# A change to a kernel

A Trainium2 kernel in raw Bass. Each change is traced through the code before it is run; then its result is given, and at the end why.

## The inputs

From the reference program:

~~~python
D_MODEL = 1024
BATCH = 1
SEQ = 512
DEPTH = 2
DEC_BATCH = 8
DEC_SEQ = 8
PAST_LEN = 256
PAGE_SIZE = 128
HEAD_DIM = 64
N_MOBA_HEADS = 4
N_SWA_HEADS = 4
SWA_GROUPS = ((128, 1), (512, 4), (2048, 16))
N_SWA_GROUPS = len(SWA_GROUPS)
N_ATTN_HEADS = N_MOBA_HEADS + N_SWA_GROUPS * N_SWA_HEADS
ATTN_IN = 3 * N_ATTN_HEADS * HEAD_DIM
ATTN_OUT = (N_MOBA_HEADS + N_SWA_HEADS) * HEAD_DIM
MOBA_BLOCK = 256
MOBA_TOPK = 3
Q_BLOCK = 128
ROPE_THETA = 10000.0
GLA_HEADS = 4
GLA_DK = D_MODEL // 2 // GLA_HEADS
GLA_DV = D_MODEL // GLA_HEADS
GLA_RANK = 16
GLA_TAU = 16.0
GLA_CHUNK = 64
GLA_IN = 2 * GLA_HEADS * GLA_DK + 2 * GLA_HEADS * GLA_DV
D_FF = 2816
CONV_W = 3
N_EVEN = (DEPTH + 1) // 2
N_ODD = DEPTH // 2
DN_ALPHA = (2.0 * DEPTH) ** 0.25
DN_BETA = (8.0 * DEPTH) ** -0.25
LN_EPS = 1e-5
RMS_EPS = 1e-6
kernel_name = "moba_dilated_gla_convffn_deepnorm_step"
~~~

The reference program's inputs, by name, type and shape:

~~~text
x_prompt: float32 [1, 512, 1024]
x_sample: float32 [8, 8, 1024]
cache_moba_kv: float32 [1, 20, 128, 2, 4, 64]
state_swa0_kv: float32 [1, 8, 128, 2, 4, 64]
state_swa1_kv: float32 [1, 8, 256, 2, 4, 64]
state_swa2_kv: float32 [1, 8, 256, 2, 4, 64]
state_gla: float32 [1, 8, 4, 128, 256]
state_ffn_conv: float32 [2, 8, 2, 5632]
page_table: int32 [8, 2]
attn_w_in: float32 [1, 1024, 3072]
attn_w_out: float32 [1, 512, 1024]
gla_w_in: float32 [1, 1024, 3072]
gla_w_a1: float32 [1, 1024, 16]
gla_w_a2: float32 [1, 16, 512]
gla_b_a: float32 [1, 512]
gla_norm_g: float32 [1, 256]
gla_w_out: float32 [1, 1024, 1024]
ln_mix_g: float32 [2, 1024]
ln_mix_b: float32 [2, 1024]
ffn_w_up: float32 [2, 1024, 5632]
ffn_conv_w: float32 [2, 3, 5632]
ffn_conv_b: float32 [2, 5632]
ffn_w_down: float32 [2, 2816, 1024]
ln_ffn_g: float32 [2, 1024]
ln_ffn_b: float32 [2, 1024]
~~~

## The kernel

This version passes the check below. Parts that the changes do not touch are left out, as marked.

~~~python
from contextlib import ExitStack
import concourse.bass as bass
from concourse import mybir
F32 = mybir.dt.float32
F32R = mybir.dt.float32r
I32 = mybir.dt.int32
U8 = mybir.dt.uint8
ALU = mybir.AluOpType
ACT = mybir.ActivationFunctionType
AXX = mybir.AxisListType.X
P = 128
D = 1024
KD = D // P
NP = 512
SEQS, T_NEW = 8, 8
NS = SEQS * T_NEW
NT = NP + NS
TILES = [(0, P), (P, P), (2 * P, P), (3 * P, P), (NP, NS)]
NTILE = len(TILES)
PQ = NP // P
HALF = 512
SPLIT = NT // 2
PRE = NP - SPLIT
HD = 64
PAGE = 128
DFF = 2816
NJ = DFF // P
DOWN_GROUPS = [(k0, min(4, NJ - k0)) for k0 in range(0, NJ, 4)]
SIDE = 2 * SEQS + 4
UP_RUNS = [(1, 0), (0, 0), (1, 1), (0, 1)]
TAIL = 2 + 2 * SEQS
ALPHA = (2.0 * 2) ** 0.25
LN_EPS = 1e-5
RMS_EPS = 1e-6
ATT_SCALE = HD ** -0.5
GH, GK, GV = 4, 128, 256
NLEV = 7
TAU = 16.0
LOWEST = -3.0e38
GROUP_PAST = [256, 128, 256, 256]
GROUP_KEPT = [256, 128, 256, 128]
GROUP_BLOCKS = [n_ // P for n_ in GROUP_KEPT]
GROUP_AT = [0, 320, 512, 832]
SCORE_COLS = 1024
S_COLS = 1152
CACHE_BLOCK = [0, 2, 3, 5]
NBLK = 6
KEPT, PERIOD = 8, 16
KEY_BLOCKS = [(GROUP_AT[g_] + GROUP_KEPT[g_], NS, g_, None) for g_ in range(4)]
# ... lines 50 to 56 stand in the diff
         + [("gla_qk", c, 4) for c in range(4)] + [("gla_a1", 0, 2)] + [("gla_vr", c, NTILE) for c in range(8)]
         + [("gla_out", c, NTILE) for c in range(4)]
         + [("up1", j, 4) for j in range(NJ)] + [("down1", c, NTILE) for c in range(2 * len(DOWN_GROUPS))])
UNIT_NO = {(k, c): n for n, (k, c, _) in enumerate(UNITS)}
STEPS_BEFORE = [sum(s for _, _, s in UNITS[:n]) for n in range(len(UNITS) + 1)]
LOADS = 2
def steps_at(kind, c, t):
    return STEPS_BEFORE[UNIT_NO[(kind, c)]] + t + 1
PAIR = [(0, 0), (0, 1), (1, 0), (0, 2), (1, 1), (0, 3), (1, 2), (0, 4), (1, 3), (1, 4)]
NORM_UNITS = []
for k_, n_ in (("attn_out", 2), ("down0", 2 * len(DOWN_GROUPS)), ("gla_out", 4), ("down1", 2 * len(DOWN_GROUPS))):
    NORM_UNITS.append([UNIT_NO[(k_, c_)] for c_ in range(n_)])
PAIRED = {units_[-2] for units_ in NORM_UNITS}
TURN_STEPS = (-6, -4, -2)
def freed(n):
    return STEPS_BEFORE[n] + PAIR.index((0, NTILE - 1)) + 1 if n in PAIRED else STEPS_BEFORE[n + 1]
def norm_steps(stage):
    m = len(NORM_UNITS[stage])
    return [(c, t) for c in range(m - 2) for t in range(NTILE)] + [(m - 2 + a, t) for a, t in PAIR]
def norm_sums(stage):
    per_half = len(NORM_UNITS[stage]) // 2
    return [(c // per_half, t) for c, t in norm_steps(stage) if c % per_half == per_half - 1]
def unit_width(n):
    kind, c, _ = UNITS[n]
    if kind in ("down0", "down1"):
        return DOWN_GROUPS[c % len(DOWN_GROUPS)][1] * HALF
    return KD * P if kind == "gla_a1" else UNIT
LEV_WITH_SAMPLE = [l < 3 or l == NLEV for l in range(NLEV + 1)]
LEV_BEFORE = [sum(1 + w for w in LEV_WITH_SAMPLE[:l]) for l in range(NLEV + 2)]
LEV_ALL = LEV_BEFORE[-1]
LEV_FIRST = 6
HEAD_STEPS = PQ + SEQS
def levels_done(m):
    h, l = divmod(m, NLEV + 1)
    return h * LEV_ALL + LEV_BEFORE[l + 1]
def decayed_of(m):
    h, l = divmod(m, NLEV + 1)
    return None if l == NLEV else h * NLEV + l
LEVEL_STEPS = GH * (NLEV + 1)
KEYS_AT = [(h_ + 1) * (NLEV + 1) for h_ in range(GH)]
LAST_ENDS_AT = LEVEL_STEPS - 5
def pieces_of(t, g):
    return g != 1 or t >= PQ - 1
ROPED = 3
K_STORES, stores_ = [], [0] * ROPED
for r_ in range(4 * NTILE):
    c_, t_ = divmod(r_, NTILE)
    stores_[r_ % ROPED] += 16 * sum(pieces_of(t_, 2 * (c_ - 2) + half_) for half_ in range(2)) if c_ >= 2 else 0
    K_STORES.append(stores_[r_ % ROPED])
V_STORES = 16 * sum(pieces_of(t_, g_) for t_ in range(NTILE) for g_ in range(4))
# ... lines 107 to 112 left out
def build_program(nc, io):
    with ExitStack() as ctx:
# ... lines 115 to 121 left out
        SLOT = NT + NS
# ... lines 123 to 134 left out
        arena = at_place("arena", [P, 25168], 27904)
        attn_side = at_place("attn_side", [P, 4 * SLOT], 5120 + 4 * SLOT)
        attn_side2 = at_place("attn_side2", [P, 4 * SLOT], 10240 + 4 * SLOT)
        gla_side = at_place("gla_side", [P, 2 * KD * SLOT], 5120)
        v_cache_reg = at_place("v_cache_reg", [P, 4 * UNIT], 19456)
        ps = ctx.enter_context(nc.psum_tensor("ps", [P, 8, HALF], F32))
        TURN = (5, 6)
        x_tok = x_reg[:, :].rearrange("p (t c) -> p t c", t=NTILE)
        xTh = xh_reg[:, :].rearrange("p (k n) -> p k n", k=KD)
        xTl = xl_reg[:, :].rearrange("p (k n) -> p k n", k=KD)
        def cut(region, at, n):
            return region[:, at:at + n]
        gb = cut(arena, 21560, 2 * D).rearrange("p (a c) -> p a c", a=2)
        v_tok = cut(arena, 0, 5120).rearrange("p (t c) -> p t c", t=NTILE)
        qkT = cut(arena, 5120, 16 * NT).rearrange("p (c n) -> p c n", c=16)
        masks = cut(arena, 14336, 1792)
        MASK_AT = [0, 512, 768, 1280]
        s_buf = cut(arena, 16128, 3584).rearrange("p (b c) -> p b c", b=2)
        pair_scores = [s_buf, raw[:, :, 0:1792]]
        values_of = [region.rearrange("p (b c) -> p b c", b=NBLK) for region in
                     [cut(v_cache_reg, s * NBLK * 256, NBLK * 256) for s in range(4)]
                     + [cut(arena, at, NBLK * 256) for at in (2560, 1024, 14336, 18176)]]
        def score_at(qi, g):
            width = (qi + 1) * P
            return [0, 512, 512 + min(width, 256), 512 + min(width, 256) + width][g]
        small = cut(arena, 19712, 216)
        mx = small[:, 0:64].rearrange("p (n g) -> p n g", g=4)
        mb = small[:, 64:96].rearrange("p (n g) -> p n g", g=2)
        nm = small[:, 96:128].rearrange("p (n g) -> p n g", g=2)
        den = small[:, 128:160].rearrange("p (n g) -> p n g", g=2)
        rden = small[:, 160:192].rearrange("p (n g) -> p n g", g=2)
        smx = small[:, 192:200].rearrange("p (n g) -> p n g", g=4)
        smb = small[:, 200:204].rearrange("p (n g) -> p n g", g=2)
        snm = small[:, 204:208].rearrange("p (n g) -> p n g", g=2)
        sden = small[:, 208:212].rearrange("p (n g) -> p n g", g=2)
        srd = small[:, 212:216].rearrange("p (n g) -> p n g", g=2)
        rope_a = cut(arena, 16128, 512)
        rope_b = cut(arena, 16640, 512)
        roped_buf = cut(arena, 17152, 1536).rearrange("p (b c) -> p b c", b=3)
        cos_t = cut(arena, 18688, 320).rearrange("p (t c) -> p t c", t=NTILE)
        sin_t = cut(arena, 19008, 320).rearrange("p (t c) -> p t c", t=NTILE)
        key_places = {step: region.rearrange("p (s b c) -> p s b c", s=4, b=GROUP_BLOCKS[step[1]]) for step, region in (
            ((0, 0), cut(x_reg, 0, 2048)), ((0, 2), cut(x_reg, 2048, 2048)), ((0, 1), cut(x_reg, 4096, 1024)),
            ((0, 3), cut(arena, 22016, 1024)), ((1, 0), cut(v_cache_reg, 4 * NBLK * 256, 2048)),
            ((1, 1), cut(x_reg, 0, 1024)), ((1, 3), cut(x_reg, 1024, 1024)), ((1, 2), cut(x_reg, 2048, 2048)))}
        def sample_pT(tile, i):
            return qkT[:, 3 * tile + i // 4, i % 4 * P:i % 4 * P + P]
# ... lines 182 to 190 stand in the diff
        o_pair = cut(attn_side2, 14 * P + 256, 256)
        qz_reg = cut(arena, 19968, 2048)
        qz = qz_reg.rearrange("p (c s h q) -> p c s h q", c=8, s=SEQS, h=4)
        hT = cut(arena, 0, NJ * NT).rearrange("p (j n) -> p j n", j=NJ)
        side = cut(arena, 12672, 2 * DFF)
        feat = cut(arena, 18304, 2 * NJ * SIDE).rearrange("p (v j r) -> p v j r", v=2, j=NJ)
        ext = cut(arena, 19184, 4 * 514).rearrange("p (u v n) -> p u v n", u=2, v=2)
        ext_s = cut(arena, 21240, 320).rearrange("p (u v s n) -> p u v s n", u=2, v=2, s=SEQS)
        conv_y = cut(arena, 21560, 4 * NT).rearrange("p (u v n) -> p u v n", u=2, v=2)
        fj = cut(arena, 23864, 2 * 2 * SIDE).rearrange("p (u v r) -> p u v r", u=2, v=2)
        tl = cut(arena, 23944, 4 * TAIL).rearrange("p (u v r) -> p u v r", u=2, v=2)
        g_v = cut(arena, 0, 5120).rearrange("p (t c) -> p t c", t=NTILE)
        g_r = cut(arena, 5120, 5120).rearrange("p (t c) -> p t c", t=NTILE)
        g_q = cut(arena, 10240, GH * NT).rearrange("p (h n) -> p h n", h=GH)
        g_k = cut(arena, 12544, GH * NT).rearrange("p (h n) -> p h n", h=GH)
        g_b = cut(arena, 14848, GH * NT).rearrange("p (h n) -> p h n", h=GH)
        g_tmp = cut(arena, 21560, GH * NT)
        lev_e = cut(arena, 17152, 2 * NT).rearrange("p (b n) -> p b n", b=2)
        att = [cut(arena, at, NT) for at in (18304, 18880, 20064, 20640)]
        from_start = cut(arena, 24592, NT)
        to_end = cut(arena, 24016, NT)
        ends = cut(arena, 21216, GH * (PQ + SEQS)).rearrange("p (h n) -> p h n", h=GH)
        lev_q = cut(arena, 21560, 2 * NT).rearrange("p (b n) -> p b n", b=2)
        lev_k = cut(arena, 22712, 2 * NT).rearrange("p (b n) -> p b n", b=2)
        g_mask = cut(arena, 19456, (NLEV + 1) * P // 4).bitcast(U8).rearrange("p (l c) -> p l c", l=NLEV + 1)
        mask_words = cut(arena, 17152, (NLEV + 1) * P).bitcast(I32).rearrange("p (l c) -> p l c", l=NLEV + 1)
        g_small = cut(arena, 19712, 64)
        g_ss = g_small[:, 0:20].rearrange("p (t h) -> p t h", t=NTILE)
        g_rs = g_small[:, 20:40].rearrange("p (t h) -> p t h", t=NTILE)
        g_ba = g_small[:, 40:44]
        g_norm = cut(arena, 19776, GV)
        seq_of_row = cut(arena, 20032, SEQS)[0:NS, :]
        g_reset = cut(arena, 20064, NT)
        g_a2 = cut(arena, 20640, 512)
        g_t1 = cut(arena, 18304, NT)
        def pair_of(at, n):
            return [cut(gla_side, at + i * n, n) for i in range(2)]
        def keys_of(h):
            return g_k[:, h, 0:NP].rearrange("p (c d) -> p c d", c=PQ)
        def sample_keys_of(h):
            return g_b[0:NS, h, 0:P]
        QZ = SEQS * 32 + 32
        qz_places = pair_of(2560, QZ)
        g_qz = [x[:, 0:SEQS * 32].rearrange("p (s n) -> p s n", s=SEQS) for x in qz_places]
        g_qz_own = [[x[:, a * P:a * P + 160].rearrange("p (s n) -> p s n", s=4)[:, :, 0:T_NEW] for a in range(2)] for x in qz_places]
        g_kz = [x.rearrange("p (s n) -> p s n", s=4) for x in pair_of(3136, 4 * P)]
        squares = cut(gla_side, 4160, GV)
# ... lines 238 to 257 left out
        turned = sem("turned")
        turned_out = sem("turned_out")
# ... lines 260 to 268 left out
        s_read = sem("s_read")
# ... lines 270 to 279 left out
        k_cached = {step: sem(f"k_cached{step[0]}{step[1]}") for step in KEY_STEPS}
        v_cached = [sem(f"v_cached{i}") for i in range(2)]
        smask_loaded = sem("smask_loaded")
        sc_done = sem("sc_done")
# ... lines 284 to 348 left out
        PAIRS = 2 * PQ
        PAIR_BATCH = [UP0 + sum(2 * P_BATCH[query_tile(m)] for m in range(n)) for n in range(PAIRS + 1)]
        BATCH_BEFORE_SAMPLE = PAIR_BATCH[PAIRS]
        KEYS_TURNED = {step: BATCH_BEFORE_SAMPLE + sum(2 * GROUP_BLOCKS[g] for _, g in KEY_STEPS[:i + 1])
                       for i, step in enumerate(KEY_STEPS)}
        BATCH_LN0 = KEYS_TURNED[KEY_STEPS[-1]] + 2 * SP_BATCH
# ... lines 355 to 393 left out
        def _(sp):
# ... lines 395 to 413 left out
            sp.wait_ge(pages_loaded, 16)
            def kept_rows(g, src):
                if GROUP_KEPT[g] == src.shape[0]:
                    return src.rearrange("(b r) h d -> r b (h d)", r=P)
                return src.rearrange("(a r) h d -> a r (h d)", r=PERIOD)[:, 0:KEPT, :]
            def page_rows(s, pg, what):
                page = sp.value_load(page_ids[0:1, 2 * s + pg:2 * s + pg + 1], min_val=0,
                                     max_val=io["cache_moba_kv"].shape[1] - 1)
                return io["cache_moba_kv"][0, bass.ds(page, 1), :, what].rearrange("o r h d -> r o (h d)")
            def load_keys(step):
                tile, g = step
                for s4 in range(4):
                    s = 4 * tile + s4
                    to = key_places[step][:, s4, :, :]
                    if g == 0:
                        for pg in range(2):
                            sp.dma_start(to[:, pg:pg + 1, :], page_rows(s, pg, 0)).then_inc(k_cached[step], 16)
                    else:
                        src = kept_rows(g, io[f"state_swa{g - 1}_kv"][0, s, :, 0])
                        sp.dma_start(to if g < 3 else to[:, 0, :], src).then_inc(k_cached[step], 16)
            def load_values(s):
                for pg in range(2):
                    sp.dma_start(values_of[s][:, pg:pg + 1, :], page_rows(s, pg, 1)).then_inc(v_cached[s // 4], 16)
                for g in range(1, 4):
                    src = kept_rows(g, io[f"state_swa{g - 1}_kv"][0, s, :, 1])
                    b = CACHE_BLOCK[g]
                    sp.dma_start(values_of[s][:, b:b + GROUP_BLOCKS[g], :] if g < 3 else values_of[s][:, b, :],
                                 src).then_inc(v_cached[s // 4], 16)
            for step in KEY_STEPS[:4]:
                load_keys(step)
            for tile in range(2):
                given = io["sample_masks"][:, tile, :]
                at = GROUP_AT[3]
                sp.dma_start(s_mask[tile][:, 0:at], given[:, 0:at]).then_inc(smask_loaded, 16)
                with nc.allow_non_contiguous_dma(reason="the kept half of the third group's old keys"):
                    sp.dma_start(s_mask[tile][:, at:at + P].rearrange("p (a r) -> p a r", r=KEPT),
                                 given[:, at:at + 2 * P].rearrange("p (a r) -> p a r", r=PERIOD)[:, :, 0:KEPT]).then_inc(smask_loaded, 16)
                sp.dma_start(s_mask[tile][:, at + P:SCORE_COLS], given[:, at + 2 * P:S_COLS]).then_inc(smask_loaded, 16)
            sp.wait_ge(steps, STEPS_BEFORE[12])
            for s in range(4):
                load_values(s)
            load_keys((1, 0))
            sp.wait_ge(v_stored, V_STORES)
            sp.wait_ge(scale_done, 4)
            load_values(4)
            sp.wait_ge(scale_done, 6)
            load_values(5)
# ... lines 461 to 474 stand in the diff
            def load_ln(n, which, l):
                for a, v in enumerate((io[f"ln_{which}_g"], io[f"ln_{which}_b"])):
                    sp.dma_start(gb_of[n][:, a, :], v[l:l + 1, :].partition_broadcast(P)
                                 .rearrange("q o c -> q (o c)")).then_inc(gb_loaded, 16)
            def ffn_up(l):
                for a, (r0, rn, src) in enumerate((
                        (0, 2 * SEQS, io["state_ffn_conv"][l].rearrange("s r c -> (s r) c")),
                        (2 * SEQS, 3, io["ffn_conv_w"][l]),
                        (2 * SEQS + 3, 1, io["ffn_conv_b"][l:l + 1, :]))):
                    sp.dma_start(side[r0:r0 + rn, :], src).then_inc(side_loaded, 16)
                base = UNIT_NO[(f"up{l}", 0)]
                with sp.Fori(0, NJ // 2) as i:
                    for u in range(2):
                        sp.wait_ge(lo_done, i * 2 + (base + u - 1))
                        slot = (base + u) % 2
                        place = raw[:, slot, :].rearrange("p (v k c) -> p v k c", v=2, k=KD)
                        for v in range(2):
                            src = (io["ffn_w_up"][l].rearrange("(k p) c -> p k c", p=P)
                                   [:, :, bass.ds((i * 2 + u) * P + v * DFF, P)])
                            sp.dma_start(place[:, v, :, :], src).then_inc(raw_loaded[slot], 16)
            def ffn_down(l, extra):
                base = UNIT_NO[(f"down{l}", 0)]
                load_unit(base)
                load_unit(base + 1)
                sp.wait_ge(conv_step, (l + 1) * NJ * 13)
                load_ln(2 * l + 1, "ffn", l)
                for i, n in enumerate(range(base + 2, base + 12 + extra)):
                    load_unit(n)
                    if l == 0:
                        for g, s in [(i % 3, i // 3 + 4 * a) for a in range(2)]:
                            rows = io[f"state_swa{g}_kv"].shape[2]
                            sp.dma_start(io[f"swa{g}_s"][0, s, 0:rows - T_NEW].rearrange("(o r) a h d -> o (r a h d)", o=8),
                                         io[f"state_swa{g}_kv"][0, s, T_NEW:rows].rearrange("(o r) a h d -> o (r a h d)", o=8)).then_inc(kv_stored, 16)
            sp.wait_ge(soT_ready, 2)
            load_ln(0, "mix", 0)
            ffn_up(0)
            ffn_down(0, 2)
            sp.wait_ge(tail_stored, 32)
            sp.dma_start(mask_words, io["level_masks"]).then_inc(gla_loaded, 16)
            with nc.allow_non_contiguous_dma(reason="512 biases, feature-major"):
                sp.dma_start(g_ba, io["gla_b_a"][0].rearrange("(h d o) -> d h o", h=GH, o=1).rearrange("d h o -> d (h o)")).then_inc(gla_loaded, 16)
            sp.dma_start(g_a2[0:16, :], io["gla_w_a2"][0]).then_inc(gla_loaded, 16)
            sp.dma_start(g_reset, io["scan_reset"]).then_inc(gla_loaded, 16)
            sp.dma_start(g_norm, io["gla_norm_g"][0:1, :].partition_broadcast(P).rearrange("q o c -> q (o c)")).then_inc(gla_loaded, 16)
            sp.dma_start(seq_of_row, io["seq_of_row"]).then_inc(gla_loaded, 16)
            out = UNIT_NO[("gla_out", 0)]
            for n in range(UNIT_NO[("gla_qk", 2)], out + 2):
# ... lines 522 to 541 left out
        def _(pe):
            batch = Count(turned)
            def turn(pieces):
# ... lines 545 to 547 left out
                if batch.n - 2 in LO_BATCHES:
                    pe.wait_ge(x_lo, LO_BATCHES.index(batch.n - 2) + 1)
# ... lines 550 to 552 left out
                last.then_inc(turned, batch.one())
# ... lines 554 to 559 left out
            def lo_here(stage_batch, n):
                pe.wait_ge(x_lo, LO_BATCHES.index(stage_batch) + n)
# ... lines 562 to 609 left out
            def scores(n, groups):
                qi, pair = query_tile(n), n % 2
                for g in groups:
                    c = 2 * g + pair
# ... lines 614 to 618 left out
                    if g >= 2:
                        pe.wait_ge(s_read, 8 * n + 2 * (g - 1))
                    elif n >= 1:
                        pe.wait_ge(s_read, 8 * n - 1 + g)
# ... lines 623 to 636 left out
                for i in range(0, len(blocks), 4):
                    turn([(j * P, pair_buffer(n)[:, b, col:col + P]) for j, (col, _, _) in enumerate(blocks[i:i + 4])])
            def values(n):
                qi, pair = query_tile(n), n % 2
                blocks = prob_blocks(qi)
                bank = (4, 7)[n % 2]
                if n >= 2:
                    pe.wait_ge(o_made, n - 1)
                seen = 0
                for merged in range(2):
                    mine = [i for i, blk in enumerate(blocks) if (blk[2] > 0) == bool(merged)]
                    for i in mine:
                        _, kt, g = blocks[i]
                        if i // 4 >= seen:
                            seen = i // 4 + 1
                            pe.wait_ge(turned_out, PAIR_BATCH[n] + P_BATCH[qi] + seen)
                        for b in range(2):
                            at = (2 * g + pair) * P + HD * b
                            pe.matmul(ps[HD * b:HD * b + HD, bank, merged * P:merged * P + P], v_tok[:, kt, at:at + HD],
                                      pair_pT[b][:, i, :], start=i == mine[0], stop=i == mine[-1], tile_position=(0, HD * b))
                if n == 0:
                    pe.wait_ge(ones_ready, 1)
                pe.wait_ge(diag_ready, n + 1)
                for b in range(2):
                    mm = pe.matmul(ps[HD * b:HD * b + HD, bank, 256:512], ones, diag[:, b, :], start=True, stop=True,
                                   tile_position=(0, HD * b))
                mm.then_inc(scale_done, 1)
            scores(0, range(4))
            scores(1, range(2))
            for n in range(PAIRS):
                turn_probs(n, 0)
                if n + 1 < PAIRS:
                    scores(n + 1, range(2, 4))
                turn_probs(n, 1)
                values(n)
                if n + 2 < PAIRS:
                    scores(n + 2, range(2))
            def turn_keys(step):
                tile, g = step
                pe.wait_ge(k_cached[step], 64 * (1 + (g == 0)))
                blocks = [(s4, pair, b) for s4 in range(4) for pair in range(2) for b in range(GROUP_BLOCKS[g])]
                for i in range(0, len(blocks), 4):
                    turn([(j * P, key_places[step][:, s4, b, pair * P:pair * P + P])
                          for j, (s4, pair, b) in enumerate(blocks[i:i + 4])])
            def sample_scores_of(step):
                tile, g = step
                pe.wait_ge(turned_out, KEYS_TURNED[step])
# ... lines 684 to 696 stand in the diff
                                   qkT[:, 8 + 2 * g + pair, NP:NT], start=pair == 0, stop=pair == 1)
                mm.then_inc(sc_done, 1)
            def turn_sample_probs(tile):
                pe.wait_ge(probs, 4 * PAIRS + 2 * tile + 2)
                for b0 in range(0, len(KEY_BLOCKS), 4):
                    turn([(j * P, sample_scores[tile][:, col:col + kn]) for j, (col, kn, _, _) in enumerate(KEY_BLOCKS[b0:b0 + 4])])
            def sample_values(tile):
                pe.wait_ge(v_cached[tile], 320)
                if tile == 0:
                    pe.wait_ge(o_made, PAIRS)
                else:
                    pe.wait_ge(so_scaled, 2)
                pe.wait_ge(turned_out, KEYS_TURNED[KEY_STEPS[-1]] + SP_BATCH * (tile + 1))
                for merged in range(2):
                    mine = [i for i, b in enumerate(KEY_BLOCKS) if (b[2] > 0) == bool(merged)]
                    cols = slice(256 * merged, 256 * merged + 256)
                    for i in mine:
                        _, kn, g, cb = KEY_BLOCKS[i]
                        if cb is None:
                            pe.matmul(ps[:, 4, cols], sample_pT(tile, i)[0:NS, :], v_tok[0:NS, PQ, g * 256:g * 256 + 256],
                                      start=i == mine[0], stop=False, skip_group_check=True)
                            continue
                        for s4 in range(4):
                            rows = slice(32 * s4, 32 * s4 + 32)
                            mm = pe.matmul(ps[rows, 4, cols], sample_pT(tile, i)[:, rows], values_of[4 * tile + s4][:, cb, :], start=False,
                                           stop=i == mine[-1], skip_group_check=True, tile_position=(0, 32 * s4))
                mm.then_inc(spv_done, 1)
            def pick_heads(tile):
                pe.wait_ge(so_scaled, 2 * tile + 2)
                rows_of = ident[:, :].rearrange("p (s h q) -> p s h q", s=4, h=4)
                for c in range(4):
                    for b in range(2):
                        mm = pe.matmul(ps[HD * b:HD * b + HD, 7, tile * P + 32 * c:tile * P + 32 * c + 32]
                                       .rearrange("p (s q) -> p s q", s=4),
                                       o_tok[:, c * P + HD * b:c * P + HD * b + HD], rows_of[:, :, 2 * (c % 2) + b, :],
                                       start=True, stop=True, tile_position=(0, HD * b))
                mm.then_inc(so_turned, 1)
            for i, step in enumerate(KEY_STEPS):
                turn_keys(step)
                if i == 0:
                    pe.wait_ge(qz_ready, 1)
                else:
                    sample_scores_of(KEY_STEPS[i - 1])
            sample_scores_of(KEY_STEPS[-1])
            turn_sample_probs(0)
            sample_values(0)
            turn_sample_probs(1)
            pick_heads(0)
            sample_values(1)
            pick_heads(1)
            pe.wait_ge(o_lo, PAIRS)
# ... lines 748 to 751 left out
            def products_before_norm(stage, groups, before_tile=None):
                sums = norm_sums(stage)
                for c, t in norm_steps(stage):
# ... lines 755 to 760 left out
                    if half == 1 and g == 0:
                        pe.wait_ge(z_read, 2 * stage * NTILE + sums.index((0, t)) + 1)
# ... lines 763 to 771 left out
            def after_ln(stage, tiles):
                for t in tiles:
# ... lines 774 to 916 left out
            for h in range(GH):
# ... lines 918 to 949 left out
                for b in range(2):
                    for s in (b, 4 + b, 2 + b, 6 + b):
                        at = 32 * (s // 4) + NS * (s % 4 // 2)
                        mm = pe.matmul(place[at:at + 32], g_qz[par][:, s, :], g_sst[h][:, s, :], start=at >= NS and b == 0, stop=b == 1,
                                       skip_group_check=True, tile_position=(0, at))
# ... lines 955 to 975 left out
        def _(act):
            batch = Count(turned_out)
            def take(dst, src_view):
                act.wait_ge(turned, batch.n + 1)
                act.activation(dst, src_view(ps[:, TURN[batch.n % 2], :]), ACT.Copy).then_inc(turned_out, batch.one())
            def take_x(t):
                r0, n = TILES[t]
                for half in range(2):
                    take(xTh[:, half * 4:half * 4 + 4, r0:r0 + n],
# ... lines 985 to 997 left out
            for n in range(12):
# ... lines 999 to 1001 left out
                for t in range(NTILE):
# ... lines 1003 to 1008 left out
                    if late == (t >= 2) and 0 <= r < 4 * NTILE:
                        rc, rt = divmod(r, NTILE)
                        r0, rn = TILES[rt]
                        take(qkT[:, 4 * rc:4 * rc + 4, r0:r0 + rn],
                             lambda b: b.rearrange("p (j c) -> p j c", j=4)[:, :, 0:rn])
            def exps(n, b):
                qi, hn = query_tile(n), 2 * n + b
                width = (qi + 1) * P
                buf = pair_scores[(n + 1) % 2][:, b]
                act.wait_ge(nm_ready, hn + 1)
                act.activation(buf[:, 0:width], buf[:, 0:width], ACT.Exp, bias=nm[:, hn, 0:1], scale=ATT_SCALE,
                               accum_out=den[:, hn, 0:1]).then_inc(probs, 1)
                end = score_at(qi, 3) + width
                act.activation(buf[:, 512:end], buf[:, 512:end], ACT.Exp, bias=nm[:, hn, 1:2], scale=ATT_SCALE,
                               accum_out=den[:, hn, 1:2]).then_inc(probs, 1)
            def take_probs(n, b):
                nblk = P_BLOCKS[query_tile(n)]
                if n >= 1 and b == 0:
                    act.wait_ge(scale_done, n)
                for b0 in range(0, nblk, 4):
                    k = min(4, nblk - b0)
                    take(pair_pT[b][:, b0:b0 + k, :], lambda bank: bank.rearrange("p (j c) -> p j c", j=4)[:, 0:k, :])
            def take_scale(n):
                act.wait_ge(scale_done, n + 1)
                if n >= 1:
                    act.wait_ge(o_made, n)
                act.activation(o_scale, ps[:, (4, 7)[n % 2], 256:512], ACT.Copy).then_inc(scale_out, 1)
            def round_out(n):
                qi, pair = query_tile(n), n % 2
                act.wait_ge(o_made, n + 1)
                act.activation(xTh[:, pair:pair + 3:2, qi * P:(qi + 1) * P], o_pair.rearrange("p (m c) -> p m c", m=2),
                               ACT.Copy).then_inc(o_hi, 1)
            exps(0, 0)
            exps(0, 1)
            for n in range(PAIRS):
                take_probs(n, 0)
                if n >= 1:
                    round_out(n - 1)
                take_probs(n, 1)
                if n + 1 < PAIRS:
                    exps(n + 1, 0)
                    exps(n + 1, 1)
                take_scale(n)
            round_out(PAIRS - 1)
            def take_keys(i):
                step = KEY_STEPS[i]
                g = step[1]
                if i >= 2:
# ... lines 1057 to 1066 stand in the diff
                    act.activation(sample_scores[tile][:, a:b], sample_scores[tile][:, a:b], ACT.Exp,
                                   bias=snm[:, tile, merged:merged + 1], scale=ATT_SCALE,
                                   accum_out=sden[:, tile, merged:merged + 1]).then_inc(probs, 1)
            def take_sample_probs(tile):
                take(qkT[0:NS, 3 * tile, 0:NP], lambda b: b[0:NS, :])
                take(qkT[:, 3 * tile + 1, 0:NP], lambda b: b)
                take(qkT[:, 3 * tile + 2, 0:2 * P], lambda b: b[:, 0:2 * P])
            def round_sample_out(tile):
                act.wait_ge(so_turned, tile + 1)
                act.activation(xTh[:, 0:4, NP + 32 * tile:NP + 32 * tile + 32],
                               ps[:, 7, tile * P:tile * P + P].rearrange("p (c n) -> p c n", c=4), ACT.Copy).then_inc(so_hi, 1)
            act.wait_ge(scale_done, PAIRS)
            for i in range(len(KEY_STEPS)):
                take_keys(i)
                if i == 5:
                    sample_exps(0)
            take_sample_probs(0)
            sample_exps(1)
            take_sample_probs(1)
            act.wait_ge(spv_done, 1)
            split_hi(12)
            round_sample_out(0)
            split_hi(13)
            round_sample_out(1)
            def ln_roots(stage):
                for t in range(NTILE):
                    n = TILES[t][1]
                    act.wait_ge(ln_var, stage * NTILE + t + 1)
                    act.activation(ln_sd[0:n, t, 0:1], ln_mv[0:n, t, 1:2], ACT.Sqrt, bias=eps_ln[0:n, 0:1]).then_inc(ln_root, 1)
                    if stage == 3:
                        continue
                    if t < 2:
                        take_x(t)
                    elif t == 2:
                        split_hi(NORM_UNITS[stage][-1] + 1)
                        take_x(2)
                    elif t == 3:
                        take_x(3)
                        if stage % 2 == 0:
                            take_sides()
                    else:
                        take_x(4)
            def take_sides():
                for v in range(2):
                    take(feat[:, v, :, :].rearrange("p j r -> p (j r)"), lambda b: b[:, 0:NJ * SIDE])
            def ffn(l):
                act.wait_ge(turned_out, batch.n)
# ... lines 1114 to 1304 left out
        def _(dve):
# ... lines 1306 to 1321 left out
            def x_los(first_batch, t):
                r0, n = TILES[t]
                for half in range(2):
# ... lines 1325 to 1332 left out
                    batch_lo(LO_BATCHES[LO_BATCHES.index(first_batch) + 2 * t + half], k0, r0, n, places)
# ... lines 1334 to 1340 left out
            for r in range(4 * NTILE):
# ... lines 1342 to 1365 left out
                if r >= 3:
                    dve.wait_ge(turned, TURNS_X + r - 2)
# ... lines 1368 to 1378 left out
            def take_scores(n, g, b):
# ... lines 1380 to 1384 left out
                dve.tensor_tensor_reduce(pair_scores[(n + 1) % 2][:, b, score_at(qi, g):score_at(qi, g) + width],
                                         ps[:, 2 * (g % 2) + b, 0:width],
                                         masks[:, MASK_AT[g] + full - width:MASK_AT[g] + full],
                                         1.0, LOWEST, ALU.add, ALU.max, acc).then_inc(s_read, 1)
            def first_scores(n):
                if n >= 2:
                    dve.wait_ge(turned, PAIR_BATCH[n - 1])
                elif n == 1:
                    dve.wait_ge(turned, UP0)
                    for i in range(ROPED):
                        dve.wait_ge(k_stored[i], stores_[i])
                for g in range(2):
                    for b in range(2):
                        take_scores(n, g, b)
            def last_scores(n):
                for b in range(2):
                    hn = 2 * n + b
                    for g in (2, 3):
                        take_scores(n, g, b)
                    dve.wait_ge(s_read, 8 * n + 6 + 2 * b)
                    dve.tensor_reduce(mb[:, hn, 1:2], mx[:, hn, 1:4], AXX, ALU.max).then_inc(vec, vs.one())
                    settle()
                    dve.tensor_scalar(nm[:, hn, :], mb[:, hn, :], -ATT_SCALE, None, ALU.mult).then_inc(nm_ready, 1)
            def scale_diagonals(n):
                dve.wait_ge(probs, 4 * n + 4)
                if n >= 1:
                    dve.wait_ge(scale_done, n)
                dve.reciprocal(rden[:, 2 * n:2 * n + 2, :], den[:, 2 * n:2 * n + 2, :]).then_inc(vec, vs.one())
                settle()
                for b in range(2):
                    for merged in range(2):
                        ins = dve.tensor_scalar(diag[:, b, merged * P:merged * P + P], ident[:, :],
                                                rden[:, 2 * n + b, merged:merged + 1], None, ALU.mult)
                ins.then_inc(diag_ready, 1)
            def scale_out_pair(n):
                dve.wait_ge(scale_out, n + 1)
                if n >= 1:
                    dve.wait_ge(o_lo, n)
                dve.tensor_tensor(o_pair, ps[:, (4, 7)[n % 2], 0:256], o_scale, ALU.mult).then_inc(o_made, 1)
            def rest_of_out(n):
                qi, pair = query_tile(n), n % 2
                dve.wait_ge(o_hi, n + 1)
                dve.tensor_tensor(xTl[:, pair:pair + 3:2, qi * P:(qi + 1) * P], o_pair.rearrange("p (m c) -> p m c", m=2),
                                  xTh[:, pair:pair + 3:2, qi * P:(qi + 1) * P].bitcast(F32), ALU.subtract).then_inc(o_lo, 1)
            first_scores(0)
            last_scores(0)
            first_scores(1)
            for n in range(PAIRS):
                scale_diagonals(n)
                if n + 1 < PAIRS:
                    last_scores(n + 1)
                if n >= 1:
                    rest_of_out(n - 1)
                if n + 2 < PAIRS:
                    first_scores(n + 2)
                scale_out_pair(n)
            rest_of_out(PAIRS - 1)
# ... lines 1442 to 1449 stand in the diff
                                             1.0, LOWEST, ALU.add, ALU.max, acc).then_inc(s_read, 1)
                dve.wait_ge(s_read, 8 * PAIRS + 4 * (tile + 1))
                dve.tensor_reduce(smb[:, tile, 1:2], smx[:, tile, 1:4], AXX, ALU.max).then_inc(vec, vs.one())
                settle()
                dve.tensor_scalar(snm[:, tile, :], smb[:, tile, :], -ATT_SCALE, None, ALU.mult).then_inc(nm_ready, 1)
            def scale_sample_out(tile):
                dve.wait_ge(probs, 4 * PAIRS + 2 * (tile + 1))
                dve.reciprocal(srd[:, tile, :], sden[:, tile, :]).then_inc(vec, vs.one())
                settle()
                dve.wait_ge(spv_done, tile + 1)
                if tile:
                    dve.wait_ge(so_turned, tile)
                for merged in range(2):
                    cols = slice(256 * merged, 256 * merged + 256)
                    dve.tensor_scalar(o_tok[:, cols], ps[:, 4, cols], srd[:, tile, merged:merged + 1], None,
                                      ALU.mult).then_inc(so_scaled, 1)
            def rest_of_sample_out(tile):
                dve.wait_ge(so_hi, tile + 1)
                dve.tensor_tensor(xTh[:, 0:4, NT + 32 * tile:NT + 32 * tile + 32],
                                  ps[:, 7, tile * P:tile * P + P].rearrange("p (c n) -> p c n", c=4),
                                  xTh[:, 0:4, NP + 32 * tile:NP + 32 * tile + 32].bitcast(F32), ALU.subtract).then_inc(soT_ready, 1)
            scale_sample_out(0)
            split_lo(12)
            rest_of_sample_out(0)
            scale_sample_out(1)
            split_lo(13)
            rest_of_sample_out(1)
            def residual(stage, half, t, step, count):
                n = TILES[t][1]
                dve.wait_ge(steps, step)
                if count <= 2 * NTILE and half == 0:
                    dve.wait_ge(x_again[t], 16)
                z = x_tok[0:n, t, half * HALF:(half + 1) * HALF]
                ins = dve.scalar_tensor_tensor(z, z, ALPHA, ps[0:n, t, :], ALU.mult, ALU.add)
                if t == PQ:
                    ins.then_inc(vec, vs.one())
                    settle()
                    ins = dve.tensor_tensor(z, ps[NS:P, t, :], z, ALU.add)
                ins.then_inc(z_read, 1)
                dve.wait_ge(z_read, count)
                dve.bn_stats(ln_stats[0:n, t, half, :], z).then_inc(vec, vs.one())
            def normalise(stage, t):
                n = TILES[t][1]
                settle()
                dve.bn_aggr(ln_mv[0:n, t, :], ln_stats[0:n, t, :, :]).then_inc(ln_var, 1)
                dve.wait_ge(ln_var, stage * NTILE + t + 1)
                if t == 0:
# ... lines 1497 to 1902 left out
def shape_constants():
# ... lines 1904 to 1913 left out
    i, past = np.arange(P)[:, None], np.arange(-3 * P, P)[None, :]
    causal = past <= i
    window = (past <= i) & (i - past <= 128)
    groups = [causal, window[:, 2 * P:], causal & ((i - past) % 4 == 0), causal & ((i - past) % 16 == 0)]
# ... lines 1918 to 1920 left out
    s4, q = row // 32, row % T_NEW
    tok = np.arange(NS)
    for g in range(4):
# ... lines 1924 to 1927 left out
        for tile in range(2):
            same = (tok // T_NEW)[None, :] == (4 * tile + s4)[:, None]
# ... lines 1930 to 1959 left out
~~~

## The check

Each version is built for the chip and then run in the instruction-level simulator with its race detector on. The run must end, and the outputs must be finite and agree with the reference within bounds. A version can fail by a data race, a semaphore race, a deadlock, NaN or inf, wrong values, a read of memory that it has not written, or a refusal by the build. The simulator fills memory that was never written with NaN and refuses most reads of bytes that still belong to an earlier tile. The race detector takes semaphore waits and drains, with what follows from them, as order. Queue order serves between TensorE's matmuls and transposes, except in the row-tile case below; on another engine it does not order a compute instruction's write after an earlier compute instruction's read, whatever the distance. It also counts as data races, when nothing orders them, two engines on one PSUM bank and 32-partition quadrant, reads included; two matmuls from different row tiles of one tiling mode into one bank and quadrant; and two Pool instructions in which different Q7 cores both read or both write the same 16 partitions, the cores being counted from each operand's start partition. A wait on an engine's compute instruction covers its earlier compute instructions. Most reads of SBUF or PSUM bytes last written under another tensor's name are refused, padding included.

## Change 1, to the kernel above

~~~diff
--- before.py
+++ after.py
@@ -50,7 +50,7 @@
 for g_ in range(4):
     for b_ in range(GROUP_BLOCKS[g_]):
         KEY_BLOCKS.append((GROUP_AT[g_] + b_ * P, P, g_, CACHE_BLOCK[g_] + b_))
-KEY_STEPS = [(tile_, g_) for tile_ in range(2) for g_ in range(4)]
+KEY_STEPS = [(0, 0), (0, 2), (0, 1), (0, 3), (1, 0), (1, 1), (1, 3), (1, 2)]
 UNIT = 2048
 UNITS = ([("attn_in", c, NTILE) for c in range(12)] + [("attn_out", c, NTILE) for c in range(2)]
          + [("up0", j, 4) for j in range(NJ)] + [("down0", c, NTILE) for c in range(2 * len(DOWN_GROUPS))]
@@ -182,9 +182,9 @@
         s_mask = [cut(arena, at, SCORE_COLS) for at in (23040, 24128)]
         sample_scores = [cut(arena, 16128 + tile * SCORE_COLS, SCORE_COLS) for tile in range(2)]
         kcT = [cut(attn_side, 0, 2048).rearrange("p (s a n) -> p s a n", s=4, a=2),
-               cut(attn_side2, 0, 1024).rearrange("p (s a n) -> p s a n", s=4, a=2)]
+               cut(attn_side2, 0, 2048).rearrange("p (s a n) -> p s a n", s=4, a=2)]
         pair_pT = [cut(region, 0, 14 * P).rearrange("p (b c) -> p b c", b=14) for region in (attn_side, attn_side2)]
-        o_tok = cut(attn_side2, 1024, 512)
+        o_tok = cut(attn_side2, 2048, 512)
         diag = cut(attn_side, 14 * P, 512).rearrange("p (b c) -> p b c", b=2)
         ones = cut(arena, 24064, HD)
         o_scale = cut(attn_side2, 14 * P, 256)
@@ -461,14 +461,14 @@
             sp.wait_ge(turned, KEYS_TURNED[0, 0])
             load_keys((1, 1))
             load_keys((1, 3))
+            sp.wait_ge(turned, KEYS_TURNED[0, 2])
+            load_keys((1, 2))
             load_values(6)
             load_values(7)
-            sp.wait_ge(turned, KEYS_TURNED[0, 2])
-            load_keys((1, 2))
             load_unit(12)
             load_unit(13)
             load_x(4, x_again)
-            for step, tiles in (((1, 1), (0,)), ((1, 2), (2, 3)), ((1, 3), (1,))):
+            for step, tiles in (((1, 1), (0,)), ((1, 3), (1,)), ((1, 2), (2, 3))):
                 sp.wait_ge(turned, KEYS_TURNED[step])
                 for t in tiles:
                     load_x(t, x_again)
@@ -684,13 +684,13 @@
                 if tile == 0:
                     pe.wait_ge(s_read, 8 * PAIRS)
                 else:
-                    pe.wait_ge(s_read, 8 * PAIRS + g + 1)
+                    pe.wait_ge(s_read, 8 * PAIRS + KEY_STEPS.index((0, g)) + 1)
                 past = GROUP_KEPT[g]
                 for pair in range(2):
                     for s4 in range(4):
                         rows = slice(32 * s4, 32 * s4 + 32)
                         pe.matmul(ps[rows, g, 0:past], qz[:, 2 * g + pair, 4 * tile + s4].rearrange("p h q -> p (h q)"),
-                                  kcT[g % 2][:, s4, pair, 0:past], start=pair == 0, stop=pair == 1, tile_position=(0, 32 * s4))
+                                  kcT[KEY_STEPS.index(step) % 2][:, s4, pair, 0:past], start=pair == 0, stop=pair == 1, tile_position=(0, 32 * s4))
                 for pair in range(2):
                     mm = pe.matmul(ps[:, g, past:past + NS],
                                    qz[:, 2 * g + pair, 4 * tile:4 * tile + 4].rearrange("p s h q -> p (s h q)"),
@@ -1057,10 +1057,10 @@
                     act.wait_ge(sc_done, i - 1)
                 if GROUP_BLOCKS[g] == 2:
                     for s4 in range(4):
-                        take(kcT[g % 2][:, s4, :, :], lambda b: b.rearrange("p (a n) -> p a n", a=2))
+                        take(kcT[i % 2][:, s4, :, :], lambda b: b.rearrange("p (a n) -> p a n", a=2))
                 else:
                     for s4 in (0, 2):
-                        take(kcT[g % 2][:, s4:s4 + 2, :, :], lambda b: b.rearrange("p (s a n) -> p s a n", s=2, a=2))
+                        take(kcT[i % 2][:, s4:s4 + 2, :, 0:P], lambda b: b.rearrange("p (s a n) -> p s a n", s=2, a=2))
             def sample_exps(tile):
                 act.wait_ge(nm_ready, 2 * PAIRS + 1 + tile)
                 for merged, (a, b) in enumerate(((0, 320), (320, SCORE_COLS))):
@@ -1442,8 +1442,9 @@
             dve.wait_ge(smask_loaded, 96)
             dve.wait_ge(turned, PAIR_BATCH[PAIRS])
             for tile in range(2):
-                for g in range(4):
-                    dve.wait_ge(sc_done, 4 * tile + g + 1)
+                for i in range(4):
+                    g = KEY_STEPS[4 * tile + i][1]
+                    dve.wait_ge(sc_done, 4 * tile + i + 1)
                     a, width = GROUP_AT[g], GROUP_KEPT[g] + NS
                     acc = smb[:, tile, 0:1] if g == 0 else smx[:, tile, g:g + 1]
                     dve.tensor_tensor_reduce(sample_scores[tile][:, a:a + width], ps[:, g, 0:width], s_mask[tile][:, a:a + width],
~~~

### Trace

**Step 1. The hunks, in order.**
- `KEY_STEPS` becomes (0,0),(0,2),(0,1),(0,3),(1,0),(1,1),(1,3),(1,2). It drives `KEYS_TURNED`, the PE loop, `take_keys` and the first loads.
- `kcT[1]` grows from 1024 to 2048 columns of `attn_side2`. `o_tok` moves from 1024 to 2048.
- SP: `load_keys((1, 2))` and its wait on `KEYS_TURNED[0, 2]` move ahead of `load_values(6)` and `(7)`. The final `load_x` loop swaps (1,3) and (1,2).
- PE: the tile-1 wait on `s_read` uses the step index. `kcT` is picked by step index.
- ACT: `kcT[i % 2]`, and one-block groups write `0:P` of each 256-column row.
- DVE: sample scores are read in step order.

**Step 2. Batch numbers.** Let B be `BATCH_BEFORE_SAMPLE`. A step has 8 × `GROUP_BLOCKS[g]` blocks in batches of four, so 4 batches for g = 0, 2 and 2 for g = 1, 3.
- Old: (0,0) B+4, (0,1) B+6, (0,2) B+10, (0,3) B+12, then 16, 18, 22, 24.
- New: (0,0) B+4, (0,2) B+8, (0,1) B+10, (0,3) B+12, (1,0) B+16, (1,1) B+18, (1,3) B+20, (1,2) B+24.

The total is still 24, so `BATCH_LN0` and the bank parity after it do not move.

**Step 3. Do the larger buffers fit and stay apart?** `SLOT` is 576 + 64 = 640, so `attn_side2` has 2560 columns. `kcT[1]` takes 0..2048 and `o_tok` 2048..2560, which ends exactly at the limit.

`kcT[1]` now covers `o_scale` at 1792..2048. The s4 = 3, a = 1 part of step 1 lands exactly there. The last reader of `o_scale` is `scale_out_pair(7)` on DVE, which increments `o_made`. ACT waits for `o_made` to reach 8 in `round_out(PAIRS - 1)`, before any `take_keys`. The older `pair_pT[1]` reads by PE lie behind `act.wait_ge(scale_done, PAIRS)`.

`o_tok` now covers `o_pair` at 2048..2304. ACT's read in `round_out(7)` increments `o_hi`, on which DVE waits in `rest_of_out(7)`. That DVE read precedes the sample reduces, and `dve.wait_ge(s_read, 8 * PAIRS + 4 * (tile + 1))` waits on later DVE instructions and covers it. `o_tok` is written only after that. These overlaps are ordered.

**Step 4. Is `kcT` overwritten too early, or misread?** Step i writes `kcT[i % 2]`, last read by step i−2. ACT waits `sc_done` at i−1, which is step i−2's count: i = 2 waits 1, i = 5 waits 4, i = 7 waits 6. That matches.

For (0,2), a batch is one s4 with (pair, b), so 512 columns fill `a=2, n=256`. For (0,1) at i = 2, a batch holds two s4 and two pairs of 128 columns. The destination `[:, s4:s4+2, :, 0:P]` has free sizes 2, 2, 128, the same as the source view. Its steps 512, 256, 1 stay within the three free dimensions. The matmul reads `0:past` = 0..128, all of it written. No unwritten columns are read.

**Step 5. PSUM banks and the score order.** PE writes bank g. Tile 0 is read in order g = 0, 2, 1, 3, so `s_read` is 64+1 after g = 0, 64+2 after g = 2, 64+3 after g = 1 and 64+4 after g = 3.

Tile 1 waits `KEY_STEPS.index((0, g)) + 1`: (1,0) waits 65, (1,1) waits 67, (1,3) waits 68, (1,2) waits 66. Each wait covers the read of that bank. DVE waits `sc_done` at 4·tile + i + 1, which is PE's own step order: 1 for (0,0), 2 for (0,2), 8 for (1,2).

The PSUM page of the Trainium skill says engines must be kept apart by bank and quadrant; these waits do so here.

**Step 6. Can the new order lock up?** ACT reaches `sample_exps(0)` after `take_keys(5)`, needing `nm_ready` at 17. That needs the four tile-0 reads, hence `sc_done` 4. PE issues scores of step 3 right after `turn_keys` of step 4, which needs nothing from `sample_exps`. Scores of step 5 need `s_read` 67, which DVE gives without ACT. No cycle shows.

**Step 7. Key places for tile 1.** (1,1) and (1,3) reuse `x_reg` 0..2048, the place of (0,0), after `KEYS_TURNED[0, 0]` = B+4. (1,2) reuses 2048..4096, the place of (0,2), after B+8. Both cover the last transposes that read those bytes. In the final loop, x tile 0 follows (1,1), tile 1 follows (1,3) at 1024..2048, and tiles 2, 3 follow (1,2). Each matches its place.

**Step 8. What guards `load_x(4, x_again)`?** Tile 4 of `x_tok` is `x_reg` columns 4096..5120, 64 partitions. `key_places` has `((0, 1), cut(x_reg, 4096, 1024))`: the same columns, 128 partitions.

The last printed SP wait before it is `sp.wait_ge(turned, KEYS_TURNED[0, 2])`. In the old order that was B+10 and (0,1) had finished at B+6, so the one wait covered (0,1). Now it is B+8, while (0,1) is turned by batches B+9 and B+10.

**Step 9. Does anything else order it?** After B+8, SP issues `load_keys((1, 2))`, `load_values(6)`, `load_values(7)`, `load_unit(12)`, `load_unit(13)` and `load_x(4, x_again)`. The printed bodies of the key loads with g > 0 and of `load_values` hold no wait.

`load_unit` and `load_x` are in lines left out. The loop in `ffn_up` shows the raw-slot rule as a wait on `lo_done` for units up to n−2. If `load_unit` follows it, that means units through 10 and 11, of the input projection, and says nothing about (0,1).

PE meanwhile, after `turn_keys((0, 2))`, runs `sample_scores_of((0, 0))`, which waits for `turned_out`, and only then `turn_keys((0, 1))` with `pe.wait_ge(k_cached[step], 64)`. SP needs none of that. The x rows can therefore be written into partitions 0..63 of 4096..5120 before or while PE transposes them.

The loading DMAs of (0,1) are also not awaited by anything on SP's path at B+8. The DMA page of the Trainium skill states that two DMAs on one engine or queue are not ordered and that the completion semaphore is the order available. So two conflicts are open: DMA write against PE read, and DMA write against DMA write.

**Step 10. The moved loads.** `load_values(6)` and `(7)` write arena 14336..15872 and 18176..19712, only later than before. `sample_values(1)` still waits `v_cached` at 320. Nothing follows from this hunk.

**Step 11. Weighing.** The buffers, parity, banks and counts agree with the new order. One covering wait lost its reach: `KEYS_TURNED[0, 2]` no longer implies that (0,1) has been turned, and `load_x(4, x_again)` overwrites that place. The race detector should report this whatever the timing; wrong sample keys would only be the consequence. The remaining doubt is a wait hidden inside `load_x` or `load_unit`. The forecast is a data race on `x_reg`.

Verdict before the run: it fails with a data race (chance of passing: 7 in 100).

### Result

The version failed with a data race.

~~~text
RaceCondition: Single-core race (core 0)
WRITE(x_reg_49) without proper synchronization with prior op READ(x_reg_49) which is PE instruction #1211, but this WRITE is only synchronized with PE instructions through #1200. The current op is SDMA packets on HWDGE queue of SP (qSPDynamicHW) engines 0,1,2,3,4,5,6,7,8,9,10,11,12,13,14,15 (#121 on engine 0).
Prior Instruction I-2387 :  PE Matmult wait:S[turned_out]>=77 out=[dt.float32@ps_set+2560:[[4096, 128], [1, 128]]] in=[dt.float32@ident_55_set:[[128, 128], [1, 128]], dt.float32@x_reg_49_set+4096:[[5120, 128], [1, 128]]] start_tensor_calc=True stop_tensor_calc=True is_transpose=True tile_size=(128, 128) tile_position=(0, 0) 
Current Instruction I-657 :  SP DMACopy out=[dt.float32@x_reg_49_set+4096:[[5120, 64], [1, 1024]]] in=[dt.float32@in_x_sample_set:[[1024, 64], [1, 1024]]] queue=qSPDynamicHW mode=Copy oob_is_err=True cce_op=AluOpType.bypass single_packet=False ant_dge_precooked=False  update:S[x_again4]+=16
Prior Instruction Traceback:
  File
~~~

## Trying a fix

Steps 8 and 9 found this. The message's SP DMACopy from `in_x_sample` into `x_reg` +4096 is `load_x(4, x_again)`; PE #1211 is a transpose of (0,1)'s keys there. SP's order reaches only #1200. The load needs `KEYS_TURNED[0, 1]`, just before it, so nothing else is delayed.

~~~diff
--- before.py
+++ after.py
@@ -468,4 +468,5 @@
             load_unit(12)
             load_unit(13)
+            sp.wait_ge(turned, KEYS_TURNED[0, 1])
             load_x(4, x_again)
             for step, tiles in (((1, 1), (0,)), ((1, 3), (1,)), ((1, 2), (2, 3))):
~~~

The wait for B+10 covers both transpose batches of (0,1), and through PE's wait on `k_cached` also the DMAs that wrote those keys. PE reaches B+10 with loads issued earlier, so no cycle arises. No count or space changes. The other key places match their waits. The remaining risk is a second fault, in a left-out user of the side regions, that the first one hid. Chance of passing: 88 in 100.

The patched version passed the check.

The run confirms that the added wait orders the tile 4 load after its last readers; the patched version was not run on a chip. The patch cures the fault and keeps every hunk of the change. It gives up only the overlap of this load with the turning of (0,1), which the old order did not have either. The printed key places show no other spot to mend. No run tested the moved value loads alone.

## Why change 1 failed

The deciding rule is that an overwrite must be ordered after the earlier reads and writes of those bytes. Between a DMA issued by SP and the reads by PE, that order has to come from waits, directly or through other waits. It comes from the code and the check's account of order.

Before the change the single wait on (0,2) stood at B+10, four batches past the end of (0,1), so it protected the place without naming it.

The DMA page of the Trainium skill places semaphore waits on the issuing sequencer, before dispatch, so on a chip nothing printed holds this DMA back either. Corrupted sample keys are possible there; not run.

The trace in hindsight. Step 8 decided it, with the recount of step 2; both hold.

The failing result settles step 9's doubt: whatever the left-out `load_unit` and `load_x` contain, it does not order the load after the (0,1) transposes. Step 9's reading of `load_unit` rested on left-out lines and was marked so.

Its second conflict, the x load against the earlier key load of (0,1), is not named by the message. The patched version does not have it, because the transposes it now waits for follow `pe.wait_ge(k_cached[step], 64 * (1 + (g == 0)))`. The passing run also supports the closings of steps 3 to 7. Step 6's words "without ACT" are too wide: the read that brings `s_read` to 67 follows `sc_done` 3, and those scores wait for `turned_out` from ACT. ACT makes these copies before `sample_exps(0)`, so the step's conclusion stands.

To carry over. When a change reorders steps whose completion counts come from one running semaphore, check every wait that names one step but also covered another: list each buffer overwritten after that wait and recompute whether the count, or some other order, still reaches the last earlier read and write of those bytes.
